# A change to a kernel

A Trainium2 kernel in raw Bass. Each change is traced through the code before it is run; then its result is given, and at the end why.

## The inputs

From the reference program:

~~~python
D_MODEL = 1024
BATCH = 1
SEQ = 2048
DEPTH = 1
GRID_W = 64
CTX_LEN = 256
D_MIX = D_MODEL
D_CONF = D_MIX // 4
D_SC = D_MIX // 4
GLA_HEADS = 4
GLA_DK = D_MIX // 4 // GLA_HEADS
GLA_DV = D_MIX // 2 // GLA_HEADS
GLA_RANK = 16
GLA_TAU = 16.0
GLA_CHUNK = 32
CONF_K = 31
SC_K = 3
N_EXPERTS = 16
EC_FACTOR = 2
D_EXPERT = D_MODEL
EPS = 1e-6
CONF_IN = 2 * D_CONF
GLA_QK = GLA_HEADS * GLA_DK
GLA_V = GLA_HEADS * GLA_DV
SC_IN = 3 * D_SC
OFF_Q = CONF_IN
OFF_K = OFF_Q + GLA_QK
OFF_V = OFF_K + GLA_QK
OFF_AF = OFF_V + GLA_V
OFF_AB = OFF_AF + GLA_RANK
OFF_R = OFF_AB + GLA_RANK
OFF_SC = OFF_R + GLA_V
D_IN = OFF_SC + SC_IN
SPLITS = [OFF_Q, OFF_K, OFF_V, OFF_AF, OFF_AB, OFF_R, OFF_SC]
kernel_name = 'hybrid_conformer_gla_shortconv_ec_moe_dit'
_drawn_inputs = setup_inputs
def setup_inputs(seed: int = 0) -> dict:
    key = jax.random.key(seed)
    ks = jax.random.split(key, 32)
    f32 = jnp.float32
    nrm = lambda k, shape, scale: jax.random.normal(k, shape, f32) * scale
    L = DEPTH
    return {
        'x': nrm(ks[0], (BATCH, SEQ, D_MODEL), 1.0),
        'c': nrm(ks[1], (BATCH, D_MODEL), 1.0),
        'ctx': nrm(ks[2], (BATCH, CTX_LEN, D_MODEL), 1.0),
        'c_ctx': nrm(ks[3], (D_MODEL,), 1.0),
        'ada_w': nrm(ks[4], (L, D_MODEL, 6 * D_MODEL), 0.5 * D_MODEL ** -0.5),
        'ada_b': nrm(ks[5], (L, 6 * D_MODEL), 0.02),
        'norm1_w': 1.0 + nrm(ks[6], (L, D_MODEL), 0.02),
        'norm2_w': 1.0 + nrm(ks[7], (L, D_MODEL), 0.02),
        'w_in': nrm(ks[8], (L, D_MODEL, D_IN), D_MODEL ** -0.5),
        'conf_dw_w': nrm(ks[9], (L, CONF_K, D_CONF), CONF_K ** -0.5),
        'conf_dw_b': nrm(ks[10], (L, D_CONF), 0.02),
        'conf_ln_w': 1.0 + nrm(ks[11], (L, D_CONF), 0.02),
        'conf_ln_b': nrm(ks[12], (L, D_CONF), 0.02),
        'gla_wa_f': nrm(ks[13], (L, GLA_RANK, GLA_QK), GLA_RANK ** -0.5),
        'gla_ba_f': nrm(ks[14], (L, GLA_QK), 0.02),
        'gla_wa_b': nrm(ks[15], (L, GLA_RANK, GLA_QK), GLA_RANK ** -0.5),
        'gla_ba_b': nrm(ks[16], (L, GLA_QK), 0.02),
        'gla_gn_w': 1.0 + nrm(ks[17], (L, GLA_V), 0.02),
        'sc_w': nrm(ks[18], (L, SC_K, D_SC), SC_K ** -0.5),
        'sc_b': nrm(ks[19], (L, D_SC), 0.02),
        'w_out': nrm(ks[20], (L, D_MIX, D_MODEL), D_MIX ** -0.5),
        'router_w': nrm(ks[21], (L, D_MODEL, N_EXPERTS), D_MODEL ** -0.5),
        'exp_w1': nrm(ks[22], (L, N_EXPERTS, D_MODEL, D_EXPERT), D_MODEL ** -0.5),
        'exp_w3': nrm(ks[23], (L, N_EXPERTS, D_MODEL, D_EXPERT), D_MODEL ** -0.5),
        'exp_w2': nrm(ks[24], (L, N_EXPERTS, D_EXPERT, D_MODEL), D_EXPERT ** -0.5),
        'final_norm_w': 1.0 + nrm(ks[25], (D_MODEL,), 0.02),
    }
def setup_inputs(seed=0):
    import zlib
    import numpy as np
    out = dict(_drawn_inputs(seed))
    spreads = {}
    factors = {'ctx': 6.679,
     'c_ctx': 8.0,
     'norm1_w': 6.098,
     'norm2_w': 23.129,
     'conf_dw_b': 64.0,
     'conf_ln_w': 200.0,
     'conf_ln_b': 200.0,
     'gla_wa_f': 3.759,
     'gla_ba_f': 64.0,
     'gla_wa_b': 2.969,
     'gla_ba_b': 64.0,
     'gla_gn_w': 64.0,
     'sc_b': 64.0,
     'final_norm_w': 22.204}
    for name, (base, spread) in spreads.items():
        noise = np.random.default_rng([zlib.crc32(name.encode()), seed]).standard_normal(out[name].shape)
        drawn = base * np.exp(spread * noise) if base else spread * noise
        out[name] = __import__('jax').numpy.asarray(drawn.astype(out[name].dtype))
    for name, factor in factors.items():
        out[name] = (out[name] * factor).astype(out[name].dtype)
    return out
~~~

## The kernel

This version passes the check below. Parts that the changes do not touch are left out, as marked.

~~~python
import math
from contextlib import ExitStack
import concourse.bass as bass
from concourse import mybir
F32 = mybir.dt.float32
F32R = mybir.dt.float32r
BF16 = mybir.dt.bfloat16
F16 = mybir.dt.float16
I32 = mybir.dt.int32
U32 = mybir.dt.uint32
ALU = mybir.AluOpType
ACT = mybir.ActivationFunctionType
AX = mybir.AxisListType
P = 128
D = 1024
KD = D // P
# ... lines 17 to 35 left out
CAP = 256
# ... lines 37 to 40 left out
def mm3(nc, out, w_hi, w_lo, x_hi, x_lo, start, stop):
    nc.tensor.matmul(out, w_hi, x_hi, start=start, stop=False)
    nc.tensor.matmul(out, w_hi, x_lo, start=False, stop=False)
    return nc.tensor.matmul(out, w_lo, x_hi, start=False, stop=stop)
# ... lines 45 to 47 left out
    def sb(name, shape, dt=F32):
        return stack.enter_context(nc.sbuf_tensor(name, shape, dt))
# ... lines 50 to 66 left out
def phase_project(nc, v, sem, block, low, top, tail):
# ... lines 68 to 88 left out
    def area(n):
        return (slice(0, LC), 0, LC) if n == 4 else (slice(n * NB, (n + 1) * NB), LC + n * NB, NB)
# ... lines 91 to 136 left out
        turned_by.append((turned_by[-1] if u else KD) + sum(len(k_steps[u, k]) for k in range(KD)))
    F, B = slice(0, DK), slice(DK, P)
    taps = [CONF_K // 2] + [t for t in range(CONF_K) if t != CONF_K // 2]
    g_tiles, a_tiles = ([i for i, (_, kind) in enumerate(tiles) if kind == k] for k in "ga")
    conv_start = [first[a_tiles[0]] + 5, first[a_tiles[1]] + 5]
    conv_stop = [first[g_tiles[1]] + 1, LAST - 3]
    NPAIR = L // P + 2
    NSTEP = L // P
    with ExitStack() as st:
        sb, _ = alloc(nc, st)
        zbuf, acc = sb("zbuf", [P, L]), sb("acc", [P, L])
        zone = nc.sbuf_base
        kd, qd, vt = sb("kd", [P, NB]), sb("qd", [P, NB]), sb("vt", [P, NB])
        ke, bs, dm, q1, kc, q4, kp = (sb(n, [P, NB]) for n in ("ke", "bs", "dm", "q1", "kc", "q4", "kp"))
        ktok, vtok, ust = (sb(n, [P, 4, P]) for n in ("ktok", "vtok", "ust"))
        pt, ost = sb("pt", [P, 4, P]), sb("ost", [P, NB])
        wab, af = sb("wab", [P, 2, P]), sb("af", [P, NB])
        begin, m_up = sb("begin", [P, NB], BF16), sb("m_up", [P, P])
        lnq = sb("lnq", [P, 1])
        mg, gsum = sb("mg", [P, 2, NB // CH]), sb("gsum", [P, NB // P])
        fac_k, fac_q = sb("fac_k", [P, NB // P, 2]), sb("fac_q", [P, NB // P, 2])
# ... lines 158 to 165 stand in the diff
        def at(name, shape, offset, dt=F32):
            return nc.alloc_sbuf_tensor_at(name, shape, dt, offset=offset)
        AREA = KD * NB * 4
        adaw = [at(f"adaw{i}", [P, KD, 256], low + int(off * AREA)) for i, off in enumerate((2, 2.5, 6, 6.5, 3, 3.5))]
        mrow, junk = at("mrow", [P, 2, 256], low + 7 * AREA), at("junk", [P, D], low + 7 * AREA + AREA // 2)
        swide, pick2 = at("swide", [P, KD, 32], low + AREA), at("pick2", [P, 2], low + AREA + KD * P)
        wraw2 = at("wraw2", [P, KD, P], low + AREA + 2 * KD * P)
        xb = [at(f"xb{i}", [P, D], zone + i * D * 4) for i in range(NX)]
        hf = [at(f"hf{i}", [P, 2 * P], zone + NX * D * 4 + i * D) for i in range(4)]
        madd = [at("madd", [P, D], zone + NX * D * 4), xb[5]]
        spare = zone + (NX + 1) * D * 4
        wa_hi, wa_lo = (at(f"wa_{n}", [P, KD, 32], spare + i * D, F32R) for i, n in enumerate(("hi", "lo")))
        m16, a16, m8, a8 = (at(n, [16, P], spare + i * P * 4) for i, n in enumerate(("m16", "a16", "m8", "a8")))
        m8, a8 = m8[0:8, :], a8[0:8, :]
        raw_rows = v.aff[:, :, :].rearrange("p t e -> p (t e)")
        crow, vrow = raw_rows[0:2 * KD, 0:P], raw_rows[:, P:2 * P]
        n8, mcol = raw_rows[0:8, 0:P], raw_rows[:, P:P + 24]
        small = v.pair_decay[:, :, :].rearrange("p h c -> p (h c)")
        st1, st2 = small[:, 0:16], small[:, 16:32]
        modt = small[:, 32:64].rearrange("p (s j) -> p s j", s=2)
# ... lines 186 to 188 left out
        S = {n: sem("b_" + n) for n in (
            "w_loaded", "w_hi_ready", "w_lo_ready", "multiplied", "act_read", "gate_ready", "z_ready", "tap_added",
# ... lines 191 to 209 left out
      "k_read": (S["k_read"], NJ), "o_read": (S["o_read"], 4 * HEADS),
# ... lines 211 to 233 left out
        def weights_of(i):
            return (wa_hi, wa_lo) if i == 0 else (whi[(i - 1) % 2], wlo[(i - 1) % 2])
# ... lines 236 to 246 left out
        vectors = [
# ... lines 248 to 259 left out
            (vrow[R_AB:R_AB + 16, :], by_row(v.ada_b[0, 0:2 * D])),
# ... lines 261 to 268 left out
        def _(sp):
# ... lines 270 to 275 left out
            def gate_weights(h):
                if h >= 2:
                    sp.wait_ge(S["logits_ready"], 5 * (h - 1))
                for f, (wa, ba) in enumerate(((v.gla_wa_f, v.gla_ba_f), (v.gla_wa_b, v.gla_ba_b))):
                    d = slice(f * DK, (f + 1) * DK)
# ... lines 281 to 331 left out
            def piece(d):
# ... lines 333 to 337 left out
                sp.dma_start(xb[d % 5][:, :], v.ada_w[0, k * P:(k + 1) * P, (2 + j) * D:(3 + j) * D]
# ... lines 339 to 372 left out
            for tile, src in ((a16[:, :], v.ada_b[0, 2 * D:4 * D]), (a8, v.ada_b[0, 4 * D:5 * D]), (n8, v.norm2_w[0])):
                sp.dma_start(tile, by_row(src)).then_inc(S["rows_loaded"], 16)
            for u in range(NSLOT):
# ... lines 376 to 384 left out
                if u == 23:
                    sp.wait_ge(S["rows_ready"], 2)
                    sp.dma_start(by_row(v.modrows[0:2 * D]), m16[:, :]).then_inc(S["rows_stored"], 16)
                    sp.dma_start(by_row(v.modrows[2 * D:3 * D]), m8).then_inc(S["rows_stored"], 16)
# ... lines 389 to 443 left out
        def _(act):
            def split(i):
# ... lines 446 to 449 left out
                nc.scalar.activation(weights_of(i)[0][:, :, 0:m], raw_of(i)[:, :, 0:m], ACT.Copy).then_inc(S["w_hi_ready"], 1)
            def evict(u):
# ... lines 452 to 457 left out
                if kind == "g":
                    wait(act, "tap_added", CONF_K * g_tiles.index(i))
                    nc.scalar.activation(zbuf[:, n * NB:(n + 1) * NB], src, ACT.Copy).then_inc(S["act_read"], 1)
# ... lines 461 to 467 left out
                nc.scalar.activation(stage[slot_of[u]][0:m, 0:w], src,
                                     ACT.Silu if kind == "r" else ACT.Copy).then_inc(S["act_read"], 1)
# ... lines 470 to 479 left out
            def value_rows(j):
# ... lines 481 to 484 left out
                nc.scalar.activation(vtok[:, 0:np_, :], bvk[:, 0:np_ * P], ACT.Copy).then_inc(S["v_read"], 1)
            def exps(j):
# ... lines 487 to 494 left out
                for fac, half, to in ((fac_k, F, 0), (fac_k, B, 1), (fac_q, F, 1), (fac_q, B, 0)):
                    nc.scalar.activation(fac[half, 0:np_, to:to + 1], end[half, :, 1 - to:2 - to], ACT.Exp, scale=1.0 / TAU)
# ... lines 497 to 510 left out
            def key_rows(j):
# ... lines 512 to 514 left out
                nc.scalar.activation(ktok[:, 0:np_, :], bvk[:, 0:np_ * P], ACT.Copy).then_inc(S["k_read"], 1)
            def early_scores(j):
# ... lines 517 to 519 left out
                nc.scalar.activation(pt[:, :, :], bsf[:, :].rearrange("p (j i) -> p j i", i=P), ACT.Copy
                                     ).then_inc(S["early_copied"], 1)
            def update(j):
# ... lines 523 to 525 left out
                nc.scalar.activation(ust[B, 0:np_, :], bu[B, 0:np_ * P], ACT.Copy).then_inc(S["u_read"], 1)
            def outputs(j):
# ... lines 528 to 530 left out
                nc.scalar.activation(ost[:, :], bsf[:, :], ACT.Copy).then_inc(S["o_read"], 1)
# ... lines 532 to 536 left out
            def root(g):
                c = slice(2 * g, 2 * g + 2)
                act.wait_ge(S["squares_ready"], 2 * g + 2)
                nc.scalar.activation(msq[:, c], ssq[:, c], ACT.Ln, bias=v.epsc[:, :], scale=1.0 / D
# ... lines 541 to 543 left out
            def normal(i):
                act.wait_ge(S["roots_ready"], i // 2 + 1)
                nc.scalar.activation(xb[i % NX][:, :], xb[i % NX][:, :], ACT.Copy, scale=rst[:, i:i + 1]
# ... lines 547 to 607 left out
        def _(dve):
            def split(i):
                m = width(i)
                dve.wait_ge(S["w_hi_ready"], i + 1)
                hi, lo = weights_of(i)
                nc.vector.tensor_tensor(lo[:, :, 0:m], raw_of(i)[:, :, 0:m], hi[:, :, 0:m],
                                        ALU.subtract).then_inc(S["w_lo_ready"], 1)
# ... lines 615 to 656 left out
            def decays(j):
# ... lines 658 to 660 left out
                nc.vector.scalar_tensor_tensor(ke[:, 0:w], zb[:, 0:w], 0.0, ke[:, 0:w], ALU.min, ALU.subtract
# ... lines 662 to 671 left out
                for half, mid, end in ((F, CH // 2 - 1, CH - 1), (B, CH // 2, 0)):
                    nc.vector.tensor_copy(mg[half, 0, 0:nch], b3[half, :, mid:mid + 1].rearrange("p c o -> p (c o)"))
                    last = nc.vector.tensor_copy(mg[half, 1, 0:nch], b3[half, :, end:end + 1].rearrange("p c o -> p (c o)"))
                last.then_inc(S["head_products"], 1)
                wait_products(dve, j, "marks")
                nc.vector.tensor_tensor(ch3(ke[:, 0:w]), b3, mg[:, 1, 0:nch].unsqueeze(2).to_broadcast([P, nch, CH]),
                                        ALU.subtract).then_inc(S["head_products"], 1)
                end2 = mg[:, 1, 0:nch].rearrange("p (a e) -> p a e", e=2)
                nc.vector.tensor_tensor(gsum[:, 0:np_], end2[:, :, 0], end2[:, :, 1], ALU.add).then_inc(S["head_products"], 1)
                if lat(j):
                    nc.vector.tensor_tensor(ch3(dm[:, :]), b3, mg[:, 0, :].unsqueeze(2).to_broadcast([P, NB // CH, CH]),
                                            ALU.subtract).then_inc(S["head_products"], 1)
# ... lines 684 to 747 left out
            def split_rows(n):
# ... lines 749 to 754 left out
                nc.vector.tensor_tensor(lo, hf[n % 4][:, :], hi, ALU.subtract).then_inc(S["h_lo_ready"], 1)
# ... lines 756 to 825 left out
        def _(pe):
            def ada(b):
                pe.wait_ge(ada_loaded[b % 6], 16 * (b // 6 + 1))
                wait(pe, "ada_read", b - 2)
                for half in range(2):
                    for g in range(4):
                        rows = slice(32 * g, 32 * g + 32)
                        last = nc.tensor.matmul(bank[b % 3][rows, 0:256], swide[:, 2 * g + half, :],
                                                adaw[b % 6][:, 2 * g + half, :], start=(half == 0), stop=(half == 1))
# ... lines 835 to 857 left out
            def unit(u):
# ... lines 859 to 870 left out
                for k in range(KD):
                    if u < NEARLY and i == 0:
                        pe.wait_ge(S["h_lo_ready"], k + 1 + (0 if n == 4 else KD * (2 * n + 2)))
                    last = mm3(nc, bank[u % NBANK][0:m, 0:w], w_hi[:, k, 0:m], w_lo[:, k, 0:m],
# ... lines 875 to 892 left out
            def scores(j):
# ... lines 894 to 899 left out
                for t in range(4):
                    o = slice(t * P, (t + 1) * P)
                    for early, (half, bk) in enumerate(((F, bsf), (B, bsb))):
                        for e in (0, 1):
                            nc.tensor.matmul(halves(bk[:, o])[:, :, e, :], (kc if e == early else dm)[half, o],
                                             halves(q1[half, o])[:, :, e, :], start=True, stop=True)
                for t in range(4):
                    for early, (half, bk) in enumerate(((F, bsf), (B, bsb))):
                        key, query = (t * P + (0, CH)[early], t * P + (CH, 0)[early])
                        last = nc.tensor.matmul(bk[half, query:query + CH], ke[half, key:key + CH],
                                                bs[half, query:query + CH], start=True, stop=True)
# ... lines 911 to 968 left out
def tail_stage(nc, v, sem, low, high):
    NBK, TILES = L // NB, NB // P
    HALF = D // 2
    NQ = 2 * NT
    def cols(t):
        return slice((t % TILES) * P, (t % TILES + 1) * P)
    def place(start):
        at = [start]
        def take(name, shape, dt=F32):
            tile = nc.alloc_sbuf_tensor_at(name, shape, dt, offset=at[0])
            at[0] += -(-math.prod(shape[1:]) * 4 // 32) * 32
            return tile
        return take, at
    if True:
        AREA = KD * NB * 4
        def area(n, part):
            return place(low + (4 * part + n) * AREA)[0]
        cat = [area(0, i)(f"cat{i}", [P, KD, NB]) for i in range(2)]
        take = area(0, 1)
        sr_first, scu_first = [take(f"srf{i}", [P, NB]) for i in range(2)], take("scuf", [P, 3, NB + 2])
        wo_hi, wo_lo = ([area(1 + i, part)(f"{n}{i}", [P, 4, D], F32R) for i in range(2)]
# ... lines 990 to 997 stand in the diff
        qp = [take(f"qp{i}", [P, NB]) for i in range(2)]
        sq, rs = [take(f"sq{i}", [P, NB]) for i in range(2)], [take(f"rs{i}", [P, NB]) for i in range(2)]
        ones = take("ones", [P, P])
        sr = [take(f"sr{i}", [P, NB]) for i in range(2)]
        v.rows_at = at[0]
        xt, h2 = [take(f"xt{i}", [P, D]) for i in range(2)], [take(f"h2{i}", [P, D]) for i in range(2)]
        v.short_at = at[0]
        scu = take("scu", [P, 3, NB + 2])
        rw, sel = take("rw", [P, KD, 32]), take("sel", [P, NE])
        pieces = take("pieces", [P, P])
        ssq, lns, rst = (take("o_" + n, [P, NT]) for n in ("ssq", "lns", "rst"))
        nmax, esum, erec = (take("o_" + n, [P, NT]) for n in ("nmax", "esum", "erec"))
        assert at[0] <= nc.sbuf_usable_end
        def gates_of(i):
            return (sr_first if i < HEADS else sr)[i % 2]
        def short_of(m):
            return scu_first if m < 2 else scu
        by, (bt, bl, bm, bi, bn) = v.bank[0:3], v.bank[3:8]
        S = {n: sem("d_" + n) for n in (
            "ones_set", "conv_loaded", "query_loaded0", "query_loaded1", "query_ahead0", "query_ahead1", "gate_loaded0", "gate_loaded1", "short_loaded",
            "w_loaded0", "w_loaded1", "w_hi_ready", "w_lo_ready",
# ... lines 1019 to 1097 left out
        def sync_body(sp):
            done(sp, "multiplied", "rows_stored")
            block_in(sp, 1)
            sp.dma_start(mb[:, :, :], v.modrows.rearrange("(j n) -> j n", n=D).partition_broadcast(P)
# ... lines 1102 to 1221 left out
        def tensor_body(pe):
            def multiply(q):
                t, half = divmod(q, 2)
                if half == 0:
                    pe.wait_ge(S["cat_lo_ready"], t + 1)
                wait(pe, "y_read", q - 2)
                c = slice(half * HALF, (half + 1) * HALF)
                for k in range(KD):
                    if t == 0:
                        pe.wait_ge(S["w_lo_ready"], k + 1)
                    last = mm3(nc, by[q % 3][:, :], ct_hi[t % 2][:, k, :], ct_lo[t % 2][:, k, :],
# ... lines 1233 to 1293 left out
        def w_high(act, k):
            act.wait_ge(S[f"w_loaded{k // 4}"], 16)
            nc.scalar.activation(wo_hi[k // 4][:, k % 4, :], raw[k // 4][:, k % 4, :], ACT.Copy).then_inc(S["w_hi_ready"], 1)
# ... lines 1297 to 1352 left out
        def scalar_body(act):
            def cat_hi(t):
# ... lines 1355 to 1360 left out
                nc.scalar.activation(ct_hi[t % 2][:, :, :], cat[t // TILES % 2][:, :, cols(t)], ACT.Copy
                                     ).then_inc(S["cat_hi_ready"], 1)
            def row_root(t):
                c = slice(t, t + 1)
# ... lines 1365 to 1368 left out
                nc.scalar.activation(lns[:, c], ssq[:, c], ACT.Ln, bias=v.epsc[:, :], scale=1.0 / D
# ... lines 1370 to 1372 left out
            def turned(t, b):
# ... lines 1374 to 1376 left out
                nc.scalar.activation(h2t[:, 4 * b:4 * b + 4, :], (bi if apart else bt)[:, :].rearrange(
                    "p (k c) -> p k c", c=P), ACT.Copy).then_inc(S["turn_read"], 1)
            def copy_pieces(t):
                act.wait_ge(S["pieces_ready"], t + 1)
                wait(act, "logits_ready", t)
                nc.scalar.activation(pieces[:, :], bl[:, P:2 * P], ACT.Copy).then_inc(S["pieces_read"], 1)
# ... lines 1383 to 1410 left out
        def w_low(dve, k):
            dve.wait_ge(S["w_hi_ready"], k + 1)
            nc.vector.tensor_tensor(wo_lo[k // 4][:, k % 4, :], raw[k // 4][:, k % 4, :], wo_hi[k // 4][:, k % 4, :],
                                    ALU.subtract).then_inc(S["w_lo_ready"], 1)
# ... lines 1415 to 1499 left out
        def vector_body(dve):
            def cat_lo(t):
                dve.wait_ge(S["cat_hi_ready"], t + 1)
                nc.vector.tensor_tensor(ct_lo[t % 2][:, :, :], cat[t // TILES % 2][:, :, cols(t)], ct_hi[t % 2][:, :, :],
                                        ALU.subtract).then_inc(S["cat_lo_ready"], 1)
            def result(q):
                t, half = divmod(q, 2)
                c = slice(half * HALF, (half + 1) * HALF)
# ... lines 1508 to 1510 left out
                if half == 0 and t >= 2:
# ... lines 1512 to 1516 left out
                if half == 0:
# ... lines 1518 to 1568 left out
def route_stage(nc, v, sem, low, high):
    SUB = 16
    GE = 8
# ... lines 1572 to 1578 left out
        def take(name, shape, dt=F32, size=4):
            tile = nc.alloc_sbuf_tensor_at(name, shape, dt, offset=at[0])
            at[0] += -(-math.prod(shape[1:]) * size // 32) * 32
            return tile
        return take, at
    if True:
        AREA = KD * NB * 4
        take, at = place(high)
        adaw = [take(f"r_adaw{i}", [P, KD, 256]) for i in range(4)]
        silu_c, bias2 = take("silu_c", [P, KD, P]), take("bias2", [P, D])
        pick, lanes = take("pick", [P, SUB, P], F16, 2), take("lanes", [P, SUB, P], F16, 2)
        apart, apart8 = take("apart", [P, P], I32), take("apart8", [P, P], I32)
        same, same8 = take("same", [P, P], BF16, 2), take("same8", [P, P])
        onesb, before, far = (take(n, [P, P], BF16, 2) for n in ("onesb", "before", "far"))
        begin = take("r_begin", [P, NE, NT], BF16, 2)
        steps16, steps_high = take("steps16", [P, SUB, GE], F16, 2), take("steps_high", [P, SUB, GE], F16, 2)
        token = take("token", [P, NT])
        steps_of, quarter = take("steps_of", [P, ROUNDS + 1, 4], I32), take("quarter", [P, 4], I32)
        row, row8, row16 = take("row", [P, 1], I32), take("row8", [P, 1], I32), take("row16", [P, 1])
        base, cand, inc, step = take("base", [P, 4], I32), take("cand", [P, 4], I32), take("inc", [P, 1]), take("step", [P, 1], I32)
        part_count, got = take("part_count", [P, 3], BF16, 2), take("got", [P, 3])
        assert at[0] <= v.rows_at
        take, at = place(v.short_at)
        afft, over, thr_wide = take("afft", [P, 2 * P]), take("over", [P, 3, 2 * P], BF16, 2), take("thr_wide", [P, P])
        above, eq, cum_above, cum_eq = (take(n, [P, NE, NT], BF16, 2) for n in ("above", "eq", "cum_above", "cum_eq"))
        assert at[0] <= v.short_at + 3 * (NB + 2) * 4
        take, at = place(low + 6 * AREA + 4096 * 1)
        hot_high, hot_low, hot_token = (take(n, [P, 2 * NT, SUB, GE], F16, 2) for n in ("hot_high", "hot_low", "hot_token"))
        slot_above, slot = take("slot_above", [P, NE, NT]), take("slot", [P, NE, NT])
        high16, low16 = take("high16", [P, NT, NE], F16, 2), take("low16", [P, NT, NE], F16, 2)
        found = take("found", [P, 2, SUB, GE], F16, 2)
        assert at[0] <= high
        bgate = [v.bank[5], v.bank[7]]
        bcnt, babove, bthr, beq, btok, bfound = (v.bank[i] for i in (0, 1, 2, 3, 4, 6))
        S = {n: sem("r_" + n) for n in (
            "apart_ready", "row_ready", "quarter_ready", "steps_made", "mask8_ready", "scan_set", "steps_set", "lanes_ready",
            "before_ready", "far_ready", "same_ready",
            "aff_turned", "aff_stored", "silu_ready", "bias_loaded", "parts_counted", "counts_summed", "thr_spread", "thr_turned",
            "masks_ready", "scans_ready", "above_ranked", "ties_ranked", "above_read", "hot_low_ready", "low_weighted",
            "tokens_placed", "hot_high_ready", "blocks_ready", "found_ready", "list_ready", "gate_ready",
            "pick_far", "pick_ready", "dve_link")}
        ada_loaded = [sem(f"r_ada{i}") for i in range(4)]
        v.aff_stored = S["aff_stored"]
        v.hot_free = (S["blocks_ready"], 1)
        def by_half(ap):
            return ap.rearrange("p t (g e) -> p (t g) e", e=GE)
        def ranked(bank):
            return bank[:, 0:NT * NE].rearrange("p (e t) -> p e t", t=NT)
        def gate_loads(sp):
            for i in range(4):
                o = 5 * D + i * 256
                sp.dma_start(adaw[i][:, :, :], v.ada_w[0, :, o:o + 256].rearrange("(k p) n -> p k n", p=P)
                             ).then_inc(ada_loaded[i], 16)
            sp.dma_start(bias2[:, :], v.ada_b[0, 5 * D:].partition_broadcast(P)).then_inc(S["bias_loaded"], 16)
# ... lines 1633 to 1653 left out
        def tables(pool):
            pool.iota(steps16[:, :, :], pattern=[[1, SUB], [0, GE]], base=0, channel_multiplier=0,
                      allow_small_or_imprecise_dtypes=True).then_inc(S["steps_set"], 1)
            pool.iota(steps_high[:, :, :], pattern=[[SUB, SUB], [0, GE]], base=int(HALF_WAY) - FAR, channel_multiplier=0,
# ... lines 1658 to 1660 left out
            pool.iota(lanes[:, :, :], pattern=[[-1, SUB], [1, P]], base=0, channel_multiplier=0,
                      allow_small_or_imprecise_dtypes=True).then_inc(S["lanes_ready"], 1)
        def wide_silu(act):
            nc.scalar.activation(silu_c[:, :, :], v.scol[:, :, 0:1].to_broadcast([P, KD, P]), ACT.Copy
                                 ).then_inc(S["silu_ready"], 1)
            nc.scalar.activation(far[:, :], v.ident[:, :], ACT.Copy, scale=float(-FAR)).then_inc(S["far_ready"], 1)
        def same_masks(dve):
            dve.wait_ge(S["apart_ready"], 1)
            nc.vector.tensor_scalar(apart8[:, :], apart[:, :], GE - 1, None, ALU.bitwise_and).then_inc(S["mask8_ready"], 1)
# ... lines 1670 to 1690 left out
        def emit(block):
            @block.tensor
            def _(pe):
# ... lines 1694 to 1736 left out
                for s in range(2):
                    r = slice(s * 64, s * 64 + 64)
                    for b in range(SUB):
                        last = nc.tensor.matmul((btok, bcnt)[s][:, 0:NE].rearrange("p (g e) -> p g e", e=GE),
                                                pick[r, b, :], found[r, :, b, :],
                                                start=(b == 0), stop=(b == SUB - 1))
                last.then_inc(S["list_ready"], 1)
            @block.scalar
            def _(act):
# ... lines 1746 to 1753 left out
                nc.scalar.activation(slot_above[:, :, :], ranked(babove), ACT.Copy).then_inc(S["above_read"], 1)
                act.wait_ge(S["steps_set"], 3)
                for t in range(TD, NT):
                    if t == TD or t % 4 == 0:
                        act.wait_ge(S["hot_low_ready"], t // 4 + 1)
                    nc.scalar.activation(hot_token[:, 2 * t:2 * t + 2, :, :], hot_low[:, 2 * t:2 * t + 2, :, :], ACT.Copy,
                                         scale=token[:, t:t + 1]).then_inc(S["tokens_placed"], 1)
            @block.vector
            def _(dve):
# ... lines 1763 to 1771 left out
                for i in range(ROUNDS):
# ... lines 1773 to 1781 left out
                    link(nc.vector.scalar_tensor_tensor(got[:, :], bcnt[:, 0:3], CAP - 0.5,
# ... lines 1783 to 1806 left out
                link(nc.vector.tensor_scalar(high16[:, :, :], token_major, HALF_WAY - (SUB - 1) / 2, None, ALU.add))
                link(nc.vector.scalar_tensor_tensor(low16[:, :, :], token_major, HALF_WAY, high16[:, :, :],
                                                    ALU.add, ALU.subtract))
                def one_hot(out, which, steps, h):
                    size = [P, h.stop - h.start, SUB, GE]
# ... lines 1812 to 1814 left out
                for t in range(0, NT, 4):
                    one_hot(hot_low, low16, steps16, slice(2 * t, 2 * t + 8)).then_inc(S["hot_low_ready"], 1)
# ... lines 1817 to 1821 left out
                for t in range(0, NT, 4):
                    one_hot(hot_high, high16, steps_high, slice(2 * t, 2 * t + 8)).then_inc(S["hot_high_ready"], 1)
                dve.wait_ge(S["blocks_ready"], 1)
                nc.vector.tensor_tensor(found[:, :, :, :].rearrange("p g b e -> p g (b e)"),
# ... lines 1826 to 1830 left out
                def gate_rows(i):
                    c = slice(i * 512, (i + 1) * 512)
# ... lines 1833 to 1844 left out
        route.wide_silu, route.same_masks, route.turn_weights, route.gate, route.emit = (
            wide_silu, same_masks, turn_weights, gate, emit)
        return route
RAW_ORDER = [(0, 0), (1, 0), (0, 1), (1, 1), (2, 0), (2, 1)]
def load_expert(sp, v, e, key):
    m, a = key
    one = bass.ds(e, 1)
    if m < 2:
        w = (v.exp_w1, v.exp_w3)[m]
        src = w[0, one, :, a * 512:(a + 1) * 512].rearrange("o (k p) n -> p (o k) n", p=P)
    else:
        src = v.exp_w2[0, one, a * 512:(a + 1) * 512, :].rearrange("o (k p) n -> p (o k) n", p=P)
    sp.dma_start(v.raw[key][:, :, :], src).then_inc(v.s_raw[key], 16)
def phase_experts(nc, v, sem, block, start):
    NI, NR = 24, 4
    FD = KD
    with ExitStack() as st:
        _, ps = alloc(nc, st)
        at = [start]
        def sb(name, shape, dt=F32):
            tile = nc.alloc_sbuf_tensor_at(name, shape, dt, offset=at[0])
# ... lines 1866 to 1878 stand in the diff
        pause = sb("epause", [P, 2])
        gates = [sb(f"gates{i}", [P, NE]) for i in range(2)]
        fw, junk = sb("fw", [P, D]), sb("fjunk", [P, D])
        ssq, msq, rst, nt = (sb("f_" + n, [P, NT + 2]) for n in ("ssq", "msq", "rst", "nt"))
        spare = [sb(f"spare{i}", [P, D]) for i in range(3)]
        gidx = v.gidx
        sidx = [sb(f"sidx{i}", [P, 1], U32) for i in range(2)]
        bh = [ps(f"bh{i}", [P, 512]) for i in range(2)]
        bt = [ps(f"ebt{i}", [P, 512]) for i in range(2)]
        by = [ps(f"eby{i}", [P, 512]) for i in range(4)]
        S = {n: sem("e_" + n) for n in (
            "w_hi_ready", "w_lo_ready", "item_multiplied", "silu_ready", "hidden_ready", "hidden_hi_ready",
            "hidden_lo_ready", "turned", "x_hi_ready", "x_lo_ready", "y_ready", "gathered0", "gathered1",
            "scattered0", "scattered1", "scatter_over", "gates_loaded0", "gates_loaded1", "scatter_index_ready",
            "pause_set", "carried", "weight_loaded", "squares_ready", "row_ready", "rows_stored", "sum_ready",
            "row_log_ready", "row_root_ready", "last_summed", "picked_ready", "picked_stored", "dve_link")}
        S["gather_index_ready"] = v.s_gather_index
        rows_loaded = [sem(f"e_rows{g}") for g in range(5)]
        ROW_GROUPS = ((0, 3), (3, 7), (7, 11), (11, 15), (15, 16))
        last_item = {(0, 0): 6, (1, 0): 7, (0, 1): 14, (1, 1): 15, (2, 0): 19, (2, 1): 23}
        def wait(eng, s, value):
            if not isinstance(value, int) or value > 0:
                eng.wait_ge(s, value)
        def item_slot(n):
            return (n % 2, n // 2 // 4) if n < 16 else (2, (n - 16) // 4)
# ... lines 1904 to 1912 stand in the diff
            g = group(t)
            if g == 0:
                return spare[t][:, :]
            i = t - ROW_GROUPS[g][0]
            return raw[RAW_ORDER[g - 1]][:, 2 * i:2 * i + 2, :].rearrange("p a b -> p (a b)")
        def loop(eng, body):
            body(0, True, False)
            with eng.Fori(1, NE - 1) as e:
                body(e, False, False)
            body(NE - 1, False, True)
        if True:
            @block.sync
            def _(sp):
                with sp.Fori(1, NE) as e:
                    for key in RAW_ORDER:
                        sp.wait_ge(S["w_lo_ready"], e * NI - (NI - 1 - last_item[key]))
                        load_expert(sp, v, e, key)
                sp.dma_start(fw[:, :], v.final_norm_w.partition_broadcast(P)).then_inc(S["weight_loaded"], 16)
                sp.wait_ge(S["scatter_over"], NE - 1)
                for g, (first, end) in enumerate(ROW_GROUPS):
                    if g:
# ... lines 1934 to 1986 left out
                    pool.indirect_dma_start(out=xs[s][:, :], out_offset=None, in_=v.x2d,
                                            in_offset=bass.IndirectOffsetOnAxis(ap=gidx[s][:, :], axis=0)
                                            ).then_inc(S[f"gathered{s}"], 16)
                pool.wait_ge(S["rows_stored"], 16 * NT)
                for s in range(2):
                    pool.wait_ge(S["picked_ready"], s + 1)
                    pool.indirect_dma_start(out=v.out0[0], out_offset=bass.IndirectOffsetOnAxis(ap=gidx[s][:, :], axis=0),
                                            in_=yo[s][:, :], in_offset=None).then_inc(S["picked_stored"], 16)
                pool.wait_ge(S["picked_stored"], 32)
            @block.tensor
            def _(pe):
                def turn(e, j):
                    s, k0 = j // 2, 4 * (j % 2)
                    pe.wait_ge(S[f"gathered{s}"], e * 16 + 16)
                    if j >= 2:
                        pe.wait_ge(S["x_lo_ready"], e * 4 + (j - 1))
                    for k in range(4):
                        last = nc.tensor.transpose(bt[j % 2][:, k * P:(k + 1) * P],
                                                   xs[s][:, (k0 + k) * P:(k0 + k + 1) * P], v.ident[:, :])
                    last.then_inc(S["turned"], 1)
# ... lines 2007 to 2013 stand in the diff
                        wait(pe, S["hidden_ready"], e * FD + (f - 1))
                        for m in range(2):
# ... lines 2016 to 2023 stand in the diff
                        turn(e + 1, 0)
                        turn(e + 1, 1)
                    for f in range(FD - NR if last_e else FD):
                        if f == 2 and not last_e:
                            turn(e + 1, 2)
                            turn(e + 1, 3)
                        n = 16 + f
                        pe.wait_ge(S["w_lo_ready"], e * NI + (n + 1))
                        pe.wait_ge(S["hidden_lo_ready"], e * FD + (f + 1))
                        if f == 0:
                            wait(pe, S["y_ready"], e * 4)
                        for s in range(2):
                            for half in range(2):
                                last = down(f, s, half)
                        last.then_inc(S["item_multiplied"], 1)
                    if last_e:
                        for s in range(2):
                            for f in range(FD - NR, FD):
                                if s == 0:
                                    pe.wait_ge(S["w_lo_ready"], e * NI + 16 + f + 1)
                                    pe.wait_ge(S["hidden_lo_ready"], e * FD + (f + 1))
                                for half in range(2):
                                    last = down(f, s, half)
                            last.then_inc(S["last_summed"], 1)
                for j in range(4):
                    turn(0, j)
                loop(pe, body)
            @block.scalar
            def _(act):
                def split(e, n):
                    key = item_slot(n)
# ... lines 2055 to 2061 stand in the diff
                def hid_hi(e, f):
                    act.wait_ge(S["hidden_ready"], e * FD + (f + 1))
                    nc.scalar.activation(ht_hi[:, f, :], hft[f % 2][:, :], ACT.Copy).then_inc(S["hidden_hi_ready"], 1)
                def tok_hi(e, j):
                    s, k0 = j // 2, 4 * (j % 2)
                    act.wait_ge(S["turned"], e * 4 + (j + 1))
                    nc.scalar.activation(xt_hi[:, k0:k0 + 4, s * P:(s + 1) * P],
                                         bt[j % 2][:, :].rearrange("p (k c) -> p k c", c=P), ACT.Copy
                                         ).then_inc(S["x_hi_ready"], 1)
                def squares(first, end):
                    for t in range(first, end):
                        first_t, end_t = ROW_GROUPS[group(t)]
                        act.wait_ge(rows_loaded[group(t)], 16 * (end_t - first_t))
                        wait(act, S["squares_ready"], t)
                        nc.scalar.activation(junk[:, :], rows(t), ACT.Square, accum_out=ssq[:, t:t + 1]
                                             ).then_inc(S["squares_ready"], 1)
                def root(first, end):
                    c = slice(first, end)
                    act.wait_ge(S["squares_ready"], end)
                    nc.scalar.activation(msq[:, c], ssq[:, c], ACT.Ln, bias=v.epsc[:, :], scale=1.0 / D
                                         ).then_inc(S["row_log_ready"], 1)
# ... lines 2083 to 2086 left out
                def body(e, first, last):
                    for f in range(FD + 1):
                        if not (first and f < NR // 2):
# ... lines 2090 to 2113 left out
                        for j in range(0, 4, 2):
                            tok_hi(e + 1, j)
                            tok_hi(e + 1, j + 1)
                            split(e, 18 + j)
                            split(e, 19 + j)
                        split(e, 22)
                        split(e, 23)
                act.wait_ge(*v.hot_free)
                for n in range(NR):
                    split(0, n)
                for j in range(4):
                    tok_hi(0, j)
                loop(act, body)
                for s in range(2):
                    act.wait_ge(S["sum_ready"], s + 1)
                    act.wait_ge(S["squares_ready"], NT + s)
                    nc.scalar.activation(junk[:, :], yo[s][:, :], ACT.Square, accum_out=ssq[:, NT + s:NT + s + 1]
                                         ).then_inc(S["squares_ready"], 1)
                    root(NT + s, NT + s + 1)
            @block.vector
            def _(dve):
# ... lines 2135 to 2141 stand in the diff
                    nc.vector.tensor_tensor(hft[f % 2][:, :], sil[f % 2][:, :], bh[f % 2][:, CAP:2 * CAP], ALU.mult
                                            ).then_inc(S["hidden_ready"], 1)
                def hid_lo(e, f):
                    dve.wait_ge(S["hidden_hi_ready"], e * FD + (f + 1))
                    nc.vector.tensor_tensor(ht_lo[:, f, :], hft[f % 2][:, :], ht_hi[:, f, :], ALU.subtract
                                            ).then_inc(S["hidden_lo_ready"], 1)
                def tok_lo(e, j):
                    s, k0 = j // 2, 4 * (j % 2)
                    dve.wait_ge(S["x_hi_ready"], e * 4 + (j + 1))
                    nc.vector.tensor_tensor(xt_lo[:, k0:k0 + 4, s * P:(s + 1) * P],
                                            bt[j % 2][:, :].rearrange("p (k c) -> p k c", c=P),
                                            xt_hi[:, k0:k0 + 4, s * P:(s + 1) * P], ALU.subtract).then_inc(S["x_lo_ready"], 1)
                def index(dst, e, s, signal):
                    nc.vector.tensor_scalar(dst[s][:, :], v.tok[:, :, s][:, bass.ds(e, 1)], 0.0, None, ALU.add
                                            ).then_inc(signal, 1)
                def roots(first, end):
                    c = slice(first, end)
                    dve.wait_ge(S["squares_ready"], end)
                    link(nc.vector.tensor_scalar(msq[:, c], ssq[:, c], 1.0 / D, EPS, ALU.mult, ALU.add))
                    rsqrt(nc, link, rst[:, c], msq[:, c], nt[:, c])
                def normal(first, end):
# ... lines 2163 to 2169 left out
                def picked(s):
# ... lines 2171 to 2174 left out
                    for half in range(2):
                        w = slice(half * 512, (half + 1) * 512)
                        nc.vector.scalar_tensor_tensor(yo[s][:, w], by[2 * s + half][:, :],
# ... lines 2178 to 2185 left out
                def result(e, s):
# ... lines 2187 to 2189 left out
                    for half in range(2):
                        w = slice(half * 512, (half + 1) * 512)
                        nc.vector.scalar_tensor_tensor(yo[s][:, w], by[2 * s + half][:, :],
                                                       gates[s][:, bass.ds(e, 1)], v.gate2[:, w],
                                                       ALU.mult, ALU.mult).then_inc(S["y_ready"], 1)
                def body(e, first, last):
# ... lines 2196 to 2198 left out
                    for f in range(FD + 1):
                        if not (first and f < NR // 2):
# ... lines 2201 to 2244 left out
                for n in range(NR):
# ... lines 2246 to 2249 left out
def trunk_kernel(nc, v):
    in_use = []
    v.prep, v.intra, v.upd, v.modrows = (nc.dram_tensor(n, shape, F32, kind="Internal").ap() for n, shape in (
        ("prep", (HEADS, P, L)), ("intra", (HEADS, P, L)), ("upd", (HEADS, P, L // P + 2, DV)), ("modrows", (3 * D,))))
# ... lines 2254 to 2257 left out
    with ExitStack() as keep:
        sb, ps = alloc(nc, keep)
# ... lines 2260 to 2268 left out
        with nc.Block() as block:
            with ExitStack() as hst:
# ... lines 2271 to 2287 left out
                v.gate2 = nc.alloc_sbuf_tensor_at("gate2", [P, D], F32, offset=low)
                v.raw = {(m, a): nc.alloc_sbuf_tensor_at(f"raw{m}{a}", [P, KD, 512] if m < 2 else [P, 4, D], F32,
                                                         offset=low + D * 4 + i * KD * 512 * 4)
# ... lines 2291 to 2295 left out
            phase_experts(nc, v, sem, block, low + D * 4 + len(RAW_ORDER) * KD * 512 * 4)
# ... lines 2297 to 2300 left out
_SCRATCH = {'mods': (2, 5 * D), 'uT': (D_IN, LT), 'accT': (2 * P, L), 'oT': (HEADS * DV, L), 'h2d': (L, D), 'x2d': (L, D)}
# ... lines 2302 to 2322 left out
~~~

## The check

Each version is built for the chip and then run in the instruction-level simulator with its race detector on. The run must end, and the outputs must be finite and agree with the reference within bounds. A version can fail by a data race, a semaphore race, a deadlock, NaN or inf, wrong values, a read of memory that it has not written, or a refusal by the build. The simulator fills memory that was never written with NaN and refuses most reads of bytes that still belong to an earlier tile.

## Change 1, to the kernel above

~~~diff
--- before.py
+++ after.py
@@ -158,8 +158,8 @@
         one = sb("one", [P, 1])
         wraw = sb("wraw", [P, KD, P])
         gap = sb("gap", [P, 8])
-        whi = [sb(f"whi{i}", [P, KD, P], F32R) for i in range(2)]
-        wlo = [sb(f"wlo{i}", [P, KD, P], F32R) for i in range(2)]
+        wpair = [sb(f"wpair{i}", [P, KD, P, 2], F32R) for i in range(2)]
+        whi, wlo = ([w[:, :, :, half] for w in wpair] for half in range(2))
         stage = [sb(f"stage{i}", [P, NB]) for i in range(NS)]
         v.state = [nc.alloc_sbuf_tensor_at(f"state{g}", [P, NPAIR, DV], F32, offset=top + g * NPAIR * DV * 4)
                    for g in range(HEADS)]
@@ -990,8 +990,8 @@
                         for part, n in enumerate(("wo_hi", "wo_lo")))
         raw = [area(1 + i, 1)(f"wo_raw{i}", [P, 4, D]) for i in range(2)]
         take = area(3, 0)
-        ct_hi = [take(f"ct_hi{i}", [P, KD, P], F32R) for i in range(2)]
-        ct_lo = [take(f"ct_lo{i}", [P, KD, P], F32R) for i in range(2)]
+        ctpair = [take(f"ctpair{i}", [P, KD, P, 2], F32R) for i in range(2)]
+        ct_hi, ct_lo = ([c[:, :, :, half] for c in ctpair] for half in range(2))
         take = area(3, 1)
         mb, h2t = take("mb", [P, 3, D]), take("h2t", [P, KD, P])
         take, at = place(high + HEADS * (L // P + 2) * DV * 4)
@@ -1866,13 +1866,13 @@
             at[0] += -(-math.prod(shape[1:]) * 4 // 32) * 32
             return tile
         raw, raw_loaded = v.raw, v.s_raw
-        shi = [sb(f"shi{i}", [P, D], F32R) for i in range(NR)]
-        slo = [sb(f"slo{i}", [P, D], F32R) for i in range(NR)]
+        split_w = [sb(f"split_w{i}", [P, 2 * D], F32R) for i in range(NR)]
         xs = [sb(f"xs{i}", [P, D]) for i in range(2)]
         at[0] += 32
         xt_hi, xt_lo = sb("xt_hi", [P, KD, CAP], F32R), sb("xt_lo", [P, KD, CAP], F32R)
         at[0] += 224
-        ht_hi, ht_lo = sb("ht_hi", [P, FD, CAP], F32R), sb("ht_lo", [P, FD, CAP], F32R)
+        htpair = sb("htpair", [P, FD, CAP, 2], F32R)
+        ht_hi, ht_lo = (htpair[:, :, :, half] for half in range(2))
         sil = [sb(f"sil{i}", [P, CAP]) for i in range(2)]
         hft = [sb(f"hft{i}", [P, CAP]) for i in range(2)]
         yo = [sb(f"yo{i}", [P, D]) for i in range(2)]
@@ -1904,9 +1904,11 @@
         def item_src(n):
             t = raw[item_slot(n)]
             return t[:, :, (n // 2 % 4) * P:(n // 2 % 4 + 1) * P] if n < 16 else t[:, (n - 16) % 4, :]
-        def item_dst(buf, n):
-            ap = buf[n % NR][:, :]
-            return ap.rearrange("p (k c) -> p k c", k=KD) if n < 16 else ap
+        def item_dst(half, n):
+            buf = split_w[n % NR]
+            if n < 16:
+                return buf[:, :].rearrange("p (k c x) -> p k c x", k=KD, x=2)[:, :, :, half]
+            return buf[:, half * D:(half + 1) * D]
         def group(t):
             return next(g for g, (first, end) in enumerate(ROW_GROUPS) if first <= t < end)
         def rows(t):
@@ -2007,7 +2009,7 @@
                 def down(f, s, half):
                     c, w, n = slice(s * P, (s + 1) * P), slice(half * 512, (half + 1) * 512), 16 + f
                     return mm3(nc, by[2 * s + half][:, :], ht_hi[:, f, c], ht_lo[:, f, c],
-                               shi[n % NR][:, w], slo[n % NR][:, w], start=(f == 0), stop=(f == FD - 1))
+                               item_dst(0, n)[:, w], item_dst(1, n)[:, w], start=(f == 0), stop=(f == FD - 1))
                 def body(e, first, last_e):
                     pe.wait_ge(S["x_lo_ready"], e * 4 + 4)
                     for f in range(FD):
@@ -2016,8 +2018,7 @@
                             n = 2 * f + m
                             pe.wait_ge(S["w_lo_ready"], e * NI + (n + 1))
                             for k in range(KD):
-                                c = slice(k * P, (k + 1) * P)
-                                last = mm3(nc, bh[f % 2][:, m * CAP:(m + 1) * CAP], shi[n % NR][:, c], slo[n % NR][:, c],
+                                last = mm3(nc, bh[f % 2][:, m * CAP:(m + 1) * CAP], item_dst(0, n)[:, k, :], item_dst(1, n)[:, k, :],
                                            xt_hi[:, k, :], xt_lo[:, k, :], start=(k == 0), stop=(k == KD - 1))
                             last.then_inc(S["item_multiplied"], 1)
                     if not last_e:
@@ -2055,7 +2056,7 @@
                     if n in (0, 1, 8, 9, 16, 20):
                         act.wait_ge(raw_loaded[key], e * 16 + 16)
                     wait(act, S["item_multiplied"], e * NI + (n - NR + 1))
-                    nc.scalar.activation(item_dst(shi, n), item_src(n), ACT.Copy).then_inc(S["w_hi_ready"], 1)
+                    nc.scalar.activation(item_dst(0, n), item_src(n), ACT.Copy).then_inc(S["w_hi_ready"], 1)
                 def silu(e, f):
                     act.wait_ge(S["item_multiplied"], e * NI + (2 * f + 2))
                     nc.scalar.activation(sil[f % 2][:, :], bh[f % 2][:, 0:CAP], ACT.Silu).then_inc(S["silu_ready"], 1)
@@ -2135,7 +2136,7 @@
                 link = linker(dve, S["dve_link"])
                 def split(e, n):
                     dve.wait_ge(S["w_hi_ready"], e * NI + (n + 1))
-                    nc.vector.tensor_tensor(item_dst(slo, n), item_src(n), item_dst(shi, n), ALU.subtract
+                    nc.vector.tensor_tensor(item_dst(1, n), item_src(n), item_dst(0, n), ALU.subtract
                                             ).then_inc(S["w_lo_ready"], 1)
                 def hid(e, f):
                     dve.wait_ge(S["silu_ready"], e * FD + (f + 1))
~~~

### Trace

1. The hunks in order.
 - phase_project: `whi`/`wlo` (four `[P, KD, P]`, 4096 B each) become two `wpair` of 8192 B, with the halves as step-2 views.
 - tail_stage: `ct_hi`/`ct_lo` become two `ctpair`, same treatment.
 - phase_experts buffers: `shi` x4 and `slo` x4 (4096 B each) become `split_w` x4 (8192 B each); `ht_hi`/`ht_lo` become `htpair`.
 - `item_dst` takes a half, interleaved for n < 16 and two contiguous halves for n >= 16.
 - `down`, the up matmuls and both splits go through `item_dst`. No semaphore is altered.

2. wpair. The total is 4 x 4096 = 2 x 8192 = 16384 B, so `stage` and later names keep their addresses. `w[:, :, :, half]` gives `[P, KD, P]` with an element step of 2, and `weights_of(i)[0][:, :, 0:m]` still slices it. ACT writes hi, DVE writes lo after `dve.wait_ge(S["w_hi_ready"], i + 1)`. Is one half overwritten by the other? Half 0 takes even words and half 1 odd words, so no. The reuse wait of ACT's `split` is in left-out lines; a slot is still one i modulo 2. The matmul takes these as its stationary operand; the partition comes from dim 0 and the later dims are element steps, which is the form the Trainium skill's SBUF page describes. The skill does not state a unit-step rule for a float32r stationary operand.

3. ctpair. 8 x 128 x 2 x 4 = 8192 B each, two fill 16384 B = AREA exactly, as four of 4096 did. `cat_lo` waits `cat_hi_ready` t+1 and `multiply` waits `cat_lo_ready` t+1, so the PE reads follow both writers. Pairing by t % 2 is unchanged. The wait ahead of `cat_hi`'s write is left out. `ct_hi[t % 2][:, k, :]` is `[P, 128]` step 2, stationary in `mm3`.

4. htpair. 8 x 256 x 2 x 4 = 16384 B, equal to two of 8192. Row f holds both halves, 2048 B. `hid_hi(e, f)` writes the even words, `hid_lo` follows `hidden_hi_ready`, and `down` follows `hidden_lo_ready` e*FD+f+1. Rows of different f do not meet. For expert e+1, `hidden_ready` depends on up matmuls that PE issues after the down matmuls of e, and matmuls complete in program order. This closes.

5. item_dst shapes. n < 16: `"p (k c x) -> p k c x"` with k=8, x=2 gives c=128, and the half-slice is `[P, 8, 128]`, matching `item_src`'s `[P, 8, 128]`. n >= 16: `[P, 1024]` against `t[:, (n - 16) % 4, :]`, `[P, 1024]`. `[:, k, :]` and `[:, w]` index these correctly. The moving operands in `down` stay contiguous.

6. Slot reuse when layouts change. Item 16 (contiguous) goes over item 12 (interleaved) in slot 0, so hi of 16 lands on words of both halves of 12. ACT waits `item_multiplied` e*24 + 13, that is items 0..12 multiplied; PE had waited `w_lo_ready` e*24+13 for item 12, so DVE's write and read of slot 0 are behind it. Middle trip e=1, n=0: the wait is 24 - 3 = 21, so item 20 of e=0 is done. Last expert: items 20..23 wait for counts up to e*24+20, which the four counted down items (16..19) supply. Closed by `wait(act, S["item_multiplied"], e * NI + (n - NR + 1))`.

7. First trip, e=0, n=0..3: that wait's value is -3..0, so it is skipped. What guards the bytes then? Only `act.wait_ge(*v.hot_free)`, with `v.hot_free = (S["blocks_ready"], 1)`, and the raw load waits. This means the buffers lie over older tiles, so addresses are needed. phase_experts starts at `low + D * 4 + len(RAW_ORDER) * KD * 512 * 4` = low + 4096 + 6 x 16384. route_stage places `hot_high` at `low + 6 * AREA + 4096 * 1`, with AREA = 16384: the same byte. Call it 0.

8. Route tiles from 0: `hot_high` 32 x 16 x 8 x 2 = 8192, so 0..8192; `hot_low` 8192..16384; `hot_token` 16384..24576; `slot_above` (16 x 16 x 4) 24576..25600; `slot` 25600..26624; `high16` to 27136; `low16` to 27648; `found` (2 x 16 x 8 x 2 = 512) 27648..28160.

9. Before the change: `shi0..3` occupied 0..16384, only `hot_high` and `hot_low`, while `slo` occupied 16384..32768, so `found` lay in `slo2`, written by DVE. Now the slots are `split_w0` 0..8192, `split_w1` 8192..16384, `split_w2` 16384..24576, `split_w3` 24576..32768. ACT's `nc.scalar.activation(item_dst(0, n), ...)` for n=3 writes every other word of 24576..32768, which covers `found` (k=3 of the slot begins at 27648).

10. Is `found` dead when ACT passes `hot_free`? DVE runs `dve.wait_ge(S["blocks_ready"], 1)` and then `nc.vector.tensor_tensor(found[:, :, :, :]...`: it is written only after the very count that frees ACT. PE then reads it in `nc.tensor.matmul((btok, bcnt)[s]..., pick[r, b, :], found[r, :, b, :]`, 32 matmuls, and only then `last.then_inc(S["list_ready"], 1)`. ACT between `hot_free` and split n=3 has three activations and `raw_loaded` waits on an earlier load; no printed wait of ACT names `found_ready` or `list_ready`.

11. Could another edge order it? `w_hi_ready` runs from ACT to DVE, the wrong direction. The ACT route block shown ends with `tokens_placed`, before `blocks_ready`. Engines have separate instruction streams ordered only by semaphores, as the Trainium skill's architecture overview says. So ACT's write to `split_w3` is unordered with DVE's write of `found` and with PE's reads of it. Formerly the overlapping write was DVE's own, after its own write of `found`; DVE's ordering after PE's reads lies in left-out lines.

12. `split_w2` over `hot_token`, and `split_w0`/`split_w1` over the other one-hots: `hot_high` and `hot_token` are inputs to the block matmuls, `hot_low` is what `hot_token` is made from, and `blocks_ready` is the same release used before, so nothing new is found there. `slot_above`, `slot`, `high16` and `low16` feed the one-hots ahead of it.

13. Weighing. Shapes, sizes and slot reuse close; the interleaved stationary step carries a small doubt about the build. The finding is ACT's split of item 3 against `found`, unordered on every schedule, so a race detector should report it whatever the timing. If it went unreported, the token list could come out corrupted. The forecast is a data race on the SBUF bytes shared by `split_w3` and `found`.

Verdict before the run: it fails with a data race (chance of passing: 6 in 100).

### Result

The version failed with a data race.

~~~text
RaceCondition: Single-core race (core 0)
WRITE(split_w3_11160) without proper synchronization with prior op WRITE(found_8111) which is DVE instruction #1156, but this WRITE is only synchronized with DVE instructions through #1155.
Prior Instruction I-11146 : DVE TensorTensor wait:S[r_blocks_ready]>=1 out=[dt.float16@found_8111_set:[[256, 128], [1, 256]]] in=[dt.float32@bank6_set:[[512, 128], [1, 256]], dt.float32@same8_8078_set:[[128, 128], [0, 2], [1, 128]]] op=AluOpType.mult  update:S[r_found_ready]++1
Current Instruction I-13140 : ACT Activation out=[dt.float32r@split_w3_11160_set:[[2048, 128], [2, 1024]]] in=[dt.float32@raw10_8030_set+128:[[4096, 128], [512, 8], [1, 128]], 0, 1, 0] func=ActivationFunctionType.Copy  update:S[e_w_hi_ready]++1
~~~

## Trying a fix

Steps 9 to 11 found it: the message's `split_w3` write by ACT is item 3's high half, ordered through DVE #1155, while `found` is written by #1156. The repair needs an edge from DVE; `w_lo_ready` at 3 supplies it, since DVE's third split formerly overwrote `found` in `slo2` without a race.

~~~diff
--- before.py
+++ after.py
@@ -2122,4 +2122,6 @@
                 act.wait_ge(*v.hot_free)
                 for n in range(NR):
+                    if n == 3:
+                        act.wait_ge(S["w_lo_ready"], 3)
                     split(0, n)
                 for j in range(4):
~~~

The third low split follows DVE's write of `found` and whatever ordered the old `slo2` write behind PE's reads, so item 3 inherits both. No deadlock is expected: DVE's splits 0 to 2 need only three `w_hi_ready` counts, which ACT gives first. No space changes. The upper part of `split_w3` likely also covers `r_adaw0`; the same wait should order that. The remaining risk is another ownership change or an uneven layout later in the experts. Chance of passing: 83 in 100.

The patched version passed the check.

The run confirms that the wait on `w_lo_ready` at 3 removes the race without a deadlock; the patched version was not run on a chip. This cures the fault. It keeps the layout and gives up the overlap of ACT's fourth high split with DVE's first three low splits. That DVE's prelude needs nothing more, and that `r_adaw0` lies under `split_w3`, were guesses at left-out lines; no run tested the latter alone.

## Why change 1 failed

A release count covers only work that precedes it. `blocks_ready` frees both ACT and DVE's write of `found`, so it cannot order ACT after that write, nor after PE's reads, which end at `list_ready`.

Before the change, ACT's `shi` ended at 16384, below `found`, and DVE overwrote `found` later in its own queue.

The architecture page calls unsynchronised concurrent access to one memory a real hazard: on a chip the token list or item 3's weights could be corrupted (not run).

The trace in hindsight. Steps 7 to 11 decided it, and they hold: the overlap and the shared release count are there as placed. Step 2's reuse wait, step 3's wait ahead of `cat_hi` and step 11's DVE order after PE's reads rested on left-out lines. The pass of the patched version settles step 2's doubt about the step-2 stationary operand for build and simulator; a chip was not run. PE's unordered reads, step 10, are closed by the order that DVE passes on through `w_lo_ready`, itself held in left-out lines and borne out by the pass.

To carry over. When a change regroups buffers laid over an earlier stage's tiles, recompute which engine now writes each old tile's bytes, and check that this engine's release follows the last write and read of that tile, not merely of its neighbours.
